# A change to a kernel

A Trainium2 kernel in raw Bass. Each change is traced through the code before it is run; then its result is given, and at the end why.

## The inputs

From the reference program:

~~~python
D_MODEL = 1024
BATCH = 1
SEQ = 256
DEPTH = 2
HEAD_DIM = 64
HEADS_PER_GROUP = 8
DILATION_GROUPS = ((128, 1), (512, 4), (2048, 16))
N_GROUPS = len(DILATION_GROUPS)
ATTN_WIDTH = N_GROUPS * HEADS_PER_GROUP * HEAD_DIM
ATTN_OUT_WIDTH = HEADS_PER_GROUP * HEAD_DIM
CONV_CH = D_MODEL
CONV_WIDTH = 31
D_FF = ((8 * D_MODEL // 3 + 255) // 256) * 256
IN_WIDTH = 3 * ATTN_WIDTH + 2 * CONV_CH + 2 * D_MODEL
ROPE_THETA = 10000.0
Q_BLOCK = 128
EPS = 1e-6
NEG = -1e30
MIX_WIDTH = D_MODEL
FOURIER_WIDTH = MIX_WIDTH // 2
N_HEADS = (MIX_WIDTH - FOURIER_WIDTH) // HEAD_DIM
N_KV_HEADS = 2
KV_GROUP = N_HEADS // N_KV_HEADS
WINDOW = 128
BLOCK = 128
D_FF_2 = 2816
CONV_WIDTH_2 = 3
Q_COLS = N_HEADS * HEAD_DIM
KV_COLS = N_KV_HEADS * HEAD_DIM
IN_COLS = FOURIER_WIDTH + Q_COLS + 2 * KV_COLS
_drawn_inputs = setup_inputs
def setup_inputs(seed=0):
    out = dict(first_inputs(seed))
    for name, value in second_inputs(seed + 1).items():
        if name != "x":
            out[name + "_2"] = value
    return out
def setup_inputs(seed=0):
    import zlib
    import numpy as np
    out = dict(_drawn_inputs(seed))
    spreads = {}
    factors = {'ffn1_norm': 3.976,
     'mix_norm': 4.738,
     'q_norm': 8.0,
     'k_norm': 8.0,
     'conv_ln_g': 3.813,
     'conv_ln_b': 3.227,
     'ffn2_norm': 4.735,
     'norm1_2': 3.7,
     'b_fourier_2': 3.787,
     'q_norm_2': 8.0,
     'k_norm_2': 8.0,
     'sink_2': 8.0,
     'g_fourier_out_2': 6.17,
     'g_attn_out_2': 5.374,
     'norm2_2': 5.554,
     'conv_b_2': 5.508}
    for name, (base, spread) in spreads.items():
        noise = np.random.default_rng([zlib.crc32(name.encode()), seed]).standard_normal(out[name].shape)
        drawn = base * np.exp(spread * noise) if base else spread * noise
        out[name] = __import__('jax').numpy.asarray(drawn.astype(out[name].dtype))
    for name, factor in factors.items():
        out[name] = (out[name] * factor).astype(out[name].dtype)
    return out
~~~

## The kernel

This version passes the check below. Parts that the changes do not touch are left out, as marked.

~~~python
import math
import numpy as np
import concourse.bass as bass
from concourse import mybir
F32 = mybir.dt.float32
F32R = mybir.dt.float32r
ALU = mybir.AluOpType
ACT = mybir.ActivationFunctionType
AX = mybir.AxisListType
P = 128
D = 1024
S = 256
KT = D // P
# ... lines 14 to 17 left out
HD = 64
HEADS = 8
GROUPS = 3
TAPS = 31
HALF = TAPS // 2
EPS = 1e-6
NEG = -1e30
TAPS_GLU, TAPS_QK, TAPS_V, TAPS_HEAD = 7, 6, 8, 16
SLOTS = 3
CW = 16 * P
UPW = 2 * HALF + S
OUT_BANKS = (6, 0, 1, 2)
OUT_BANKS2 = (0, 1, 2, 7)
QK_CHUNKS = 6
ROWS = 2 * QK_CHUNKS
# ... lines 33 to 35 left out
QK0 = GLU0 + 8
V0 = QK0 + 12
GATE0 = V0 + 2
# ... lines 39 to 52 left out
P1 = {}
P2 = {}
def _columns(table, spec):
    at = 0
# ... lines 57 to 60 left out
NP1 = _columns(P1, [("ffn1", 8), ("mix", 8), ("ffn2", 8), ("final", 8), ("glu_b", 16), ("qk_b", 24),
                    ("gate_b", 16), ("qk_g", 6), ("conv_w", 8 * TAPS), ("conv_b", 8), ("ln_g", 8),
# ... lines 63 to 65 left out
C = {}
NCONST = _columns(C, [("ident", P), ("ones", P), ("heads", P), ("rot", P), ("cos1", S), ("sin1", S),
                      ("cos2", S), ("sin2", S), ("eps", 1),
                      ("sums", 2 * HD - 2), ("mask1", 4 * S), ("mask2", 2 * S)])
# ... lines 70 to 73 left out
LN_BANK = 1
QK_ORDER = ((0, 0), (1, 0), (0, 2), (1, 2), (0, 4), (1, 4), (0, 1), (1, 1), (0, 3), (1, 3), (0, 5), (1, 5))
def qk_tile(i):
    of_k, c = QK_ORDER[i]
    return 2 * (QK_CHUNKS * of_k + c)
def qk_gain(i):
    of_k, c = QK_ORDER[i]
    return GROUPS * of_k + c // 2
def spread_at(i):
    return {8: [0], 9: [1], 10: [2], 11: [3], 12: [4], 13: [5]}.get(i, [])
def late_spread_at(t):
    return {0: [6, 7], 1: [8, 9], 2: [10], 3: [11]}.get(t, [])
def half_chunk_1(c):
    return PROJ0 <= c < FFN2_0
def half_chunk_2(c):
    return c in (B_K, B_V, B_SEQ, B_WO0 + 3, B_WO0 + 4)
class Count:
    def __init__(self, start):
        self.n = dict(start)
        self.loops = []
        self.followed = set()
    def at(self, name, ahead=0):
        v = self.n.get(name, 0) + ahead
        for reg, per in self.loops:
            if per.get(name, 0):
                v = reg * per[name] + v
        return v
    def up(self, name, k=1):
        self.n[name] = self.n.get(name, 0) + k
        self.followed.add(name)
# ... lines 104 to 106 left out
        before = dict(self.n), self.followed
# ... lines 108 to 110 left out
        before = dict(self.n), self.followed
# ... lines 112 to 116 left out
    def leave(self, before, times):
        _, per = self.loops.pop()
        before, outer = before
        wrong = {k: (self.n[k] - before.get(k, 0), per.get(k, 0)) for k in self.followed
                 if self.n[k] - before.get(k, 0) not in (0, per.get(k, 0))}
        assert not wrong, wrong
        self.followed = outer
        for k, v in per.items():
            self.n[k] = before.get(k, 0) + v * times
_FFN_LOOP = dict(hi=3, lo=3, pe=3, slot=3, load0=16, load1=16, load2=16, half=1, up=2, silu=2, prod=2,
                 hidhi=2, hid=2)
PER_FFN1 = dict(_FFN_LOOP)
PER_FFN2 = dict(_FFN_LOOP, tap0=2, conv3=2, link=2)
def _stream(chunks):
    return dict(hi=chunks, lo=chunks, pe=chunks, slot=chunks, load0=16 * chunks // 3,
                load1=16 * chunks // 3, load2=16 * chunks // 3)
def _ffns(n):
    return dict(half=n * (PAIRS - 1), up=n * JT, silu=n * JT, prod=n * JT, hidhi=n * JT, hid=n * JT,
                dpair=3 * n)
PER_LAYER1 = dict(
    _stream(CHUNKS1), **_ffns(2), x=16, sq=16, stat=4, std=4, h32=16, hhi=16, h=16, prm=1,
    bv=32, sig=8, u=8, z=12, qstat=12, qstd=2, qrstd=2, qbc=12, zg=12, turn0=6 * 64, turn1=6 * 64, rope=12, qk=12, bg=1, v=3, gate=8,
    s=16, nm=16, p=16, rd=8, pn=16, pt=16, ptc=16, o=8, yc=4, ythi=2, yth=2,
    conv=8, mu=1, cc=8, csq=4, cvar=1, cstd=1, cn=4, cs=4, cshi=4, csh=4, mix=4, mixhi=4, mixh=4,
    ssum=3, link=2 * 3 + 1 + 2 * 2 + KT * (TAPS - 1) + 12 + 2 + 4)
PER_LAYER2 = dict(
    _stream(CHUNKS2), **_ffns(1), x=8, sq=8, ssum=2, stat=2, std=2, h32=8, hhi=8, h=8, prm=1,
    z=3, zsq=3, qstat=2, qvar=2, qstd=2, qrstd=2, rot=3, rope=3, qbc=3, qk=3, v=1, s=4, nm=16, p=16, pn=8, pt=8, ptc=8,
    o=4, yc=4, asq=4, asum=1, astat=1, astd=1, uhi=2, uh=2, dft=1, ghi=4, g=4, seq=1, fhi=2, f=2, yf=2, fsum=1, fstat=1,
    fstd=1, mf=4, mixhi=4, mixh=4, wo=1, tap0=JT, conv3=JT, link=1 + 2 * 2 + 3 + 1 + 8 + 2 + 1 + 2 + 1 + 1 + JT)
class Semaphores:
    NAMES = ("const", "prmld", "gains", "xld0", "xld1", "xld2", "xld3", "load0a", "hi0a", "lo0a", "bv", "mask1", "mask2",
             "spread2", "hi", "lo", "pe", "x", "sq", "stat", "std", "h32", "hhi", "h", "prm", "silu", "prod", "hidhi", "hid",
             "half", "sig", "u", "z", "zg", "turn0", "turn1", "zsq", "qstat", "qvar", "qstd", "qrstd", "qbc", "bg", "rot",
             "rope", "qk", "v", "gate", "s", "nm", "p", "pt", "ptc", "o", "ythi", "yth", "conv", "mu", "cc", "csq", "cvar",
             "cstd", "cn", "cs", "cshi", "csh", "mix", "mixhi", "mixh", "link", "out", "up", "tap0", "dpair", "conv3",
             "uhi", "uh", "dft", "ghi", "g", "seq", "fhi", "f", "ssum", "rd", "pn", "yc", "asq", "asum", "astat", "astd",
             "yf", "fsum", "fstat", "fstd", "mf", "wo")
def build(nc, d):
    sem = {n: nc.alloc_semaphore("s_" + n) for n in Semaphores.NAMES}
    load = [nc.alloc_semaphore(f"s_load{i}") for i in range(SLOTS)]
    state = {"at": -(-nc.sbuf_base // 64) * 64}
    def sb(name, shape, dt, at=None):
        size = int(np.prod(shape[1:])) * 4
        if at is None:
            at = state["at"]
            state["at"] += -(-size // 64) * 64
        return nc.alloc_sbuf_tensor_at(name, shape, dt, offset=at)
# ... lines 165 to 171 left out
    const = sb("const", [P, C["mask1"]], F32)
    eps = const[:, C["eps"]:C["eps"] + 1]
# ... lines 174 to 178 left out
    qk_bg = sb("qk_bg", [P, 4 * QK_CHUNKS], F32)
    gate_hb = sb("gate_hb", [P, 16], F32)
    std = sb("std", [P, 2, S], F32)
    rstd = sb("rstd", [P, 2, S], F32)
    small = sb("small", [P, 96], F32)
    at_a = state["at"]
    qk = sb("qk", [P, 24, S], F32)
# ... lines 186 to 195 left out
    at_u = state["at"]
    upad = sb("upad", [P, KT, UPW], F32)
    n_hi = sb("n_hi", [P, KT, S], F32R, at_u)
    n_lo = sb("n_lo", [P, KT, S], F32R, at_u + KT * S * 4)
    yt_hi = sb("yt_hi", [P, 4, S], F32R, at_u)
    yt_lo = sb("yt_lo", [P, 4, S], F32R, at_u + 4096)
    cv = sb("cv", [P, KT, S], F32)
    gate = sb("gate", [P, 16, S], F32)
    bv = sb("bv", [P, GROUPS * 512], F32, at_u + (KT * UPW + KT * S) * 4)
    spread = sb("spread", [P, 2 * ROWS * HD], F32, at_u + (KT * UPW + KT * S) * 4 + 10240)
    at_t = state["at"]
    z = sb("z", [P, 2, S], F32)
    zsq = sb("zsq", [P, 2, S], F32)
    state["at"] += 4096
# ... lines 210 to 218 stand in the diff
    pt_sb = sb("pt_sb", [P, 2, 4, P], F32, at_t + 4096)
    sgm = sb("sgm", [P, 2, S], F32, at_t)
    f_hi = sb("f_hi", [P, 4, S], F32R, at_a)
    f_lo = sb("f_lo", [P, 4, S], F32R, at_a + 4096)
    qk2 = sb("qk2", [P, 5, S], F32, at_a + 8192)
    v2 = sb("v2", [P, 2, P], F32, at_a + 13312)
    epsv = sb("epsv", [P, S], F32, at_a + 14336)
    pt2 = sb("pt2", [P, 2, 4, P], F32, at_a + 16384)
# ... lines 227 to 230 left out
    p2 = sb("p2", [P, 2, 2, 2, S + 4], F32, at_t + 2048)
    zsq2 = sb("zsq2", [P, 2, S], F32, at_t)
    ub = sb("ub", [P, 2, 2, S + 2], F32, at_a)
    c3 = sb("c3", [P, 2, 2, S], F32, at_a + 6144)
    g_hi = sb("g_hi", [P, 2, 2, 512], F32R, at_u)
    g_lo = sb("g_lo", [P, 2, 2, 512], F32R, at_u + 8192)
    yf = sb("yf", [P, 4, S], F32, at_u + 16384)
    ysq = sb("ysq", [P, 4, S], F32, at_u + 20480)
    spread2 = sb("spread2", [P, 2, 3 * P], F32, at_u + 24576)
    assert at_u + 28672 <= at_t
    psum = nc.alloc_psum_tensor("bank", [P, 8, 512], F32)
    bank = [psum[:, i, :] for i in range(8)]
    ident = const[:, C["ident"]:C["ident"] + P]
    ones = const[:, C["ones"]:C["ones"] + P]
    heads = const[:, C["heads"]:C["heads"] + P]
    rot = const[:, C["rot"]:C["rot"] + P]
    nmx, den, rden, _, nsink = (small[:, 16 * i:16 * i + 16] for i in range(5))
    def col(table, name, i=0):
        return prm[:, table[name] + i:table[name] + i + 1]
# ... lines 250 to 252 left out
        return t.rearrange("p (i e) -> p e i", e=2)
    def evens_first(t):
        return t.rearrange("p (e i) -> p e i", e=2)
    def sp_program(sp):
        cnt = Count({})
        def chunk(c, src, half):
            sp.wait_ge(sem["lo"], cnt.up("lo"))
            w = CW // 2 if half else CW
# ... lines 261 to 271 stand in the diff
                before = cnt.enter(i, dict(lo=3))
                for k in range(3):
                    chunk(cb + k, stream[i * 3 + (layer * chunks + cb + k)], False)
                cnt.leave(before, PAIRS)
        def first_stream(stream):
            sp.wait_ge(sem["lo"], cnt.up("lo"))
            sp.dma_start(raw[:, 0, 0:CW // 2], stream[0][:, 0:CW // 2]).then_inc(sem["load0a"], 16)
            sp.dma_start(raw[:, 0, CW // 2:CW], stream[0][:, CW // 2:CW]).then_inc(load[0], 16)
            for k in range(1, 3):
                chunk(k, stream[k], False)
            with sp.Fori(0, PAIRS - 1) as i:
# ... lines 283 to 286 left out
        for l in range(L):
# ... lines 288 to 292 left out
            sp.dma_start(bv[:, :], d["bv"][l]).then_inc(sem["bv"], 16)
            if l == 0:
                sp.dma_start(mask_f[:, :, :].rearrange("p a b -> p (a b)"), d["const"][:, C["mask1"]:C["mask2"]])\
                    .then_inc(sem["mask1"], 16)
            sp.dma_start(spread[:, :], d["spread"]).then_inc(sem["bv"], 16)
            for c in range(VA0, FFN2_0):
                chunk(c, d["w1"][l * CHUNKS1 + c], half_chunk_1(c))
                i = c - QK0 - 5
                if 0 <= i < 2 * QK_CHUNKS:
                    turn_halves(i)
            ffn_stream(l, d["w1"], FFN2_0, CHUNKS1)
            cnt.end(layer, dict(lo=CHUNKS1, zg=2 * QK_CHUNKS, rope=2 * QK_CHUNKS))
        for l in range(L):
            layer = cnt.begin()
            chunk(0, d["w2"][l * CHUNKS2], half_chunk_2(0))
            if l == 0:
                sp.dma_start(mask2[:, :, :].rearrange("p a b -> p (a b)"), d["const"][:, C["mask2"]:NCONST])\
                    .then_inc(sem["mask2"], 16)
                halves = d["spread"].rearrange("p (j c) -> p j c", j=2)
                sp.dma_start(spread2[:, :, :], halves[:, :, 0:3 * P]).then_inc(sem["spread2"], 16)
# ... lines 313 to 318 left out
    def pe_program(pe):
        cnt = Count(dict(lo=SLOTS))
# ... lines 321 to 326 left out
        def take(name, k=1):
            pe.wait_ge(sem[name], cnt.up(name, k))
        def tile(part, c, i, n=P):
            return part[:, c % SLOTS, i * P:i * P + n]
        def gates_and_values(t):
            c, out = GATE0 + t, bank[GATE_BANKS[t % 2]]
            take("lo")
            late = late_spread_at(t)
            for k in range(KT):
                if k == 2 and t:
                    value_pair(t - 1)
                if k in (4, 7) and late:
                    late_spread(late.pop(0))
                for j in range(2):
                    last = mm3(out[:, j * S:(j + 1) * S], tile(hi, c, 2 * k + j), tile(lo, c, 2 * k + j),
                               h_hi[:, k, :], h_lo[:, k, :], start=(k == 0 and j == 0))
            last.then_inc(sem["pe"], 1)
        def pairs(c, out, k0, nk, a_hi, a_lo, start, ready=None, stat_after=None, by_halves=False):
            if by_halves:
                pe.wait_ge(sem["lo0a"], 1)
            else:
                take("lo")
            for k in range(nk):
# ... lines 350 to 366 left out
        def spare_products(n):
            for _ in range(n):
                mm(bank[6][:, 0:S], ones, const[:, C["cos1"]:C["cos1"] + S], start=True, stop=True)
        def summed_stat():
            take("ssum")
            pe.wait_ge(sem["const"], 16)
# ... lines 373 to 376 left out
        def down(c, first=False):
            take("lo")
            for k in range(2):
# ... lines 380 to 382 left out
                last.then_inc(sem["half" if k == 0 else "pe"], 1)
# ... lines 384 to 422 left out
        def qk_tail1(i):
            if 1 <= i <= 2 * QK_CHUNKS:
                take("z")
                m = (i - 1) % QK_CHUNKS
                if i - 1 == QK_CHUNKS:
                    pe.wait_ge(sem["qstd"], cnt.at("qstd", 1))
                w = C["sums"] + HD - 2 - 2 * m
                for j in range(2):
                    last = mm(bank[7][j * HD:(j + 1) * HD, 0:S], const[:, w:w + HD], zgsq[:, j, :], start=(m == 0),
                              stop=(m == QK_CHUNKS - 1), skip_group_check=True)
                last.then_inc(sem["qstat"], 1)
            for c in spread_at(i):
                if c == 0:
                    take("qrstd")
                if c >= 2:
                    pe.wait_ge(sem["qk"], first["qk"] + c - 1)
                for j in range(2):
                    half = slice(j * HD, (j + 1) * HD)
                    at = j * ROWS * HD + c * P
                    last = mm(bank[3 + 2 * (c % 2) + j][:, 0:S], spread[half, at:at + P], rstd[half, 0, :],
                              start=True, stop=True)
                last.then_inc(sem["qbc"], 1)
        def late_spread(c):
            if c == QK_CHUNKS:
                take("qrstd")
            pe.wait_ge(sem["qk"], first["qk"] + c)
            for j in range(2):
                at = j * ROWS * HD + (c - QK_CHUNKS) * P
                last = mm(bank[LN_BANK][:, j * S:(j + 1) * S], spread[:, at:at + P], rstd[:, 1, :], start=True, stop=True)
            last.then_inc(sem["qbc"], 1)
        def score_pair(u):
# ... lines 454 to 457 left out
            for g in range(GROUPS):
                n = S if g == 0 else P
                cols = slice(0, S) if g == 0 else slice(qt * P, (qt + 1) * P)
                for e in range(2):
                    r = slice(e * HD, (e + 1) * HD)
                    last = mm(bank[3 + e][:, at:at + n], qk[r, 4 * g + hp, qt * P:(qt + 1) * P],
                              qk[r, 12 + 4 * g + hp, cols], start=(g == 0), stop=True, skip_group_check=True)
# ... lines 465 to 476 left out
        def value_pair(u):
# ... lines 478 to 481 left out
            for b, (g, kt) in enumerate(((0, 0), (0, 1), (1, qt), (2, qt))):
                for e in range(2):
                    v = g * 512 + (2 * hp + e) * HD
                    last = mm(bank[Y_BANK][e * HD:(e + 1) * HD, qt * P:(qt + 1) * P], v_sb[:, kt, v:v + HD],
# ... lines 486 to 505 left out
        def layer1(l):
            first["qk"] = cnt.at("qk")
# ... lines 508 to 522 left out
            pe.wait_ge(sem["bv"], cnt.up("bv", 32))
# ... lines 524 to 533 left out
            pe.wait_ge(sem["qk"], first["qk"] + QK_CHUNKS)
            score_pair(0)
            for t in range(8):
                if t == 0:
                    take("v")
                if t >= 2:
                    pe.wait_ge(sem["gate"], cnt.at("gate", t - 1))
                gates_and_values(t)
                transpose_pair(t)
                if t == 3:
                    pe.wait_ge(sem["qk"], first["qk"] + 2 * QK_CHUNKS)
# ... lines 545 to 611 left out
        def head_stats(i):
            take("zsq")
            if i == 2:
                pe.wait_ge(sem["qvar"], cnt.at("qvar", 1))
# ... lines 616 to 619 left out
            if i:
                last.then_inc(sem["qstat"], 1)
        def turned(i):
            take("z")
            if i:
                pe.wait_ge(sem["rope"], first["rope"] + i)
            width = S if i == 0 else 2 * S
            at = 0 if i == 0 else 2 * i - 1
            mm(bank[6][:, 0:width], rot, zz[:, at:at + width // S, :], start=True, stop=True).then_inc(sem["rot"], 1)
        def head_norms(i):
# ... lines 630 to 634 left out
            last.then_inc(sem["qbc"], 1)
        def scores2(h):
            if h in (0, 2):
                pe.wait_ge(sem["qk"], first["qk"] + 2 + h // 2)
# ... lines 639 to 655 left out
        def values2(h):
            pe.wait_ge(sem["ptc"], cnt.at("ptc", 2 * h + 2))
            if h == 0:
                take("v")
                pe.wait_ge(sem["rope"], first["rope"] + 3)
# ... lines 661 to 827 left out
    def act_program(act):
        cnt = Count(dict(pe=SLOTS))
        now = {"x": x, "wide": sq}
        fn = nc.scalar.activation
        def take(name, k=1):
            act.wait_ge(sem[name], cnt.up(name, k))
        def split(c, half=False):
            s = c % SLOTS
            w = CW // 2 if half else CW
            act.wait_ge(load[s], cnt.up(f"load{s}", 16))
            act.wait_ge(sem["pe"], cnt.up("slot"))
            fn(hi[:, s, 0:w], raw[:, s, 0:w], ACT.Copy).then_inc(sem["hi"], 1)
        def load_sqrt():
            act.wait_ge(sem["const"], 16)
            fn(small[:, 90:91], eps, ACT.Sqrt)
        def final_norm():
# ... lines 844 to 847 left out
            act.wait_ge(sem["const"], 16)
            take("stat")
            fn(std[:, 0, :], bank[7][:, 0:S], ACT.Sqrt, scale=1.0 / D, bias=eps).then_inc(sem["std"], 1)
# ... lines 851 to 859 left out
        def projection(c0, half):
            for m in range(KT):
                split(c0 + m + 2, half(c0 + m + 2))
# ... lines 863 to 866 left out
        def scaled_std():
            load_sqrt()
            take("stat")
            fn(std[:, 0, :], bank[7][:, 0:S], ACT.Sqrt, scale=1.0 / D, bias=eps).then_inc(sem["std"], 1)
# ... lines 871 to 881 left out
        def ffn1(cb):
# ... lines 883 to 891 left out
            with act.Fori(0, PAIRS - 2) as i:
# ... lines 893 to 897 left out
                take("half")
# ... lines 899 to 913 left out
            split(c + 5)
            cnt.up("half")
            cnt.up("pe", 4)
        def qk_step1(i):
            take("pe")
            if i < 2 * QK_CHUNKS:
                src = bank[(QK0 + i) % 3]
                if i >= 3:
# ... lines 922 to 928 stand in the diff
                take("qstat")
            if i in (QK_CHUNKS, 2 * QK_CHUNKS):
                fn(std[:, 0, :], bank[7][:, 0:S], ACT.Sqrt, scale=1.0 / HD, bias=eps).then_inc(sem["qstd"], 1)
            if i < 2 * QK_CHUNKS:
                for j in range(2):
                    last = fn(zgsq[:, j, :], src[:, j * S:(j + 1) * S], ACT.Square, bias=col(P1, "qk_b", qk_tile(i) + j))
                last.then_inc(sem["z"], 1)
        def exps_pair(u):
            for e in range(2):
                take("nm")
                i = 2 * u + e
                fn(p_sb[:, e, :], p_sb[:, e, :], ACT.Exp, scale=-1.0, bias=nmx[:, i:i + 1],
                   accum_out=den[:, i:i + 1]).then_inc(sem["p"], 1)
        def normed_pair(u):
            take("rd")
            for e in range(2):
                i = 2 * u + e
                fn(p_sb[:, e, :], p_sb[:, e, :], ACT.Copy, scale=rden[:, i:i + 1]).then_inc(sem["pn"], 1)
# ... lines 947 to 953 left out
        def first_high(half):
            cols = slice(half * CW // 2, (half + 1) * CW // 2)
            if half == 0:
# ... lines 957 to 959 left out
            fn(hi[:, 0, cols], raw[:, 0, cols], ACT.Copy).then_inc(sem["hi0a" if half == 0 else "hi"], 1)
# ... lines 961 to 972 left out
        def layer1(l):
# ... lines 974 to 988 left out
            fn(std[:, 0, :], bank[7][:, 0:S], ACT.Sqrt, scale=1.0 / D, bias=eps)
            fn(small[:, 92:94], bank[6][:, 0:2], ACT.Sqrt, scale=1.0 / D, bias=eps).then_inc(sem["std"], 1)
# ... lines 991 to 997 left out
            for t in range(8):
# ... lines 999 to 1001 left out
                if t >= 2:
                    act.wait_ge(sem["u"], cnt.at("u", t - 1))
                fn(sgm[:, t % 2, :], bank[c % 3][:, S:2 * S], ACT.Sigmoid, bias=col(P1, "glu_b", 8 + t))\
                    .then_inc(sem["sig"], 1)
            take("u", 8)
            take("bg")
            for i in range(2 * QK_CHUNKS + 2):
                split(QK0 + i + 2)
                qk_step1(i)
            take("rope", 3)
            take("v", 3)
            take("qk", QK_CHUNKS)
            cnt.up("qk", QK_CHUNKS)
            for t in range(8):
                exps_pair(t)
                normed_pair(t)
                split(GATE0 + t + 2, half_chunk_1(GATE0 + t + 2))
                if t:
                    take("o")
                    if t % 2 == 0:
                        y_copy(t // 2 - 1)
                take("pe")
                for j in range(2):
                    last = fn(gate[:, 2 * t + j, :], bank[GATE_BANKS[t % 2]][:, j * S:(j + 1) * S], ACT.Tanh, scale=0.5,
                              bias=gate_hb[:, 2 * t + j:2 * t + j + 1])
                last.then_inc(sem["gate"], 1)
# ... lines 1028 to 1039 left out
            fn(std[:, 0, :], bank[LN_BANK][:, 0:S], ACT.Sqrt, scale=1.0 / D, bias=eps).then_inc(sem["cstd"], 1)
            def norm_silu(p):
                take("cn")
                for j in range(2):
                    t = 2 * p + j
                    last = fn(cv[:, t, :], sq[:, t, :], ACT.Silu, scale=col(P1, "ln_g", t), bias=col(P1, "ln_b", t))
# ... lines 1046 to 1071 left out
        def tap0(u, at):
            take("up")
            for e in range(2):
                last = fn(c3[:, u, e, :], ub[:, u, e, 0:S], ACT.Identity, scale=at(4 * e), bias=at(4 * e + 3))
# ... lines 1076 to 1079 left out
        def ffn2(cb):
            split(cb + 2)
            scaled_std()
            tap0(0, lambda q: col(P2, "conv", q))
# ... lines 1084 to 1086 left out
            tap0(1, lambda q: col(P2, "conv", 8 + q))
            silu2(1)
            cnt.up("pe", 2)
            with act.Fori(0, PAIRS - 2) as i:
                before = cnt.enter(i, PER_FFN2)
                def at(u):
                    return lambda q: prm[:, bass.ds(i * 16 + (P2["conv"] + 16 + 8 * u + q), 1)]
# ... lines 1094 to 1100 left out
                take("half")
# ... lines 1102 to 1107 left out
            tap0(0, lambda q: col(P2, "conv", 16 * (PAIRS - 1) + q))
# ... lines 1109 to 1112 left out
            tap0(1, lambda q: col(P2, "conv", 16 * (PAIRS - 1) + 8 + q))
# ... lines 1114 to 1117 left out
            cnt.up("half")
# ... lines 1119 to 1121 left out
        def head_inputs(i):
            take("pe")
            nt, at = (1, 0) if i == 0 else (2, 2 * i - 1)
            src = two(bank[i])[:, 0:nt, :]
            fn(zsq2[:, 0:nt, :], src, ACT.Square).then_inc(sem["zsq"], 1)
            fn(zz[:, at:at + nt, :], src, ACT.Copy, scale=col(P2, "k_g" if i == 0 else "q_g")).then_inc(sem["z"], 1)
        def head_std(i):
            take("qvar")
            fn(std[:, i, :], std[:, i, :], ACT.Sqrt).then_inc(sem["qstd"], 1)
        def exps2(h):
            for i in range(4):
                take("nm")
                at = 4 * h + i
                src = p2[:, h % 2, i // 2, i % 2, 0:S + 1]
                fn(src, src, ACT.Exp, scale=-1.0, bias=nmx[:, at:at + 1], accum_out=den[:, at:at + 1]).then_inc(sem["p"], 1)
# ... lines 1137 to 1145 left out
        def dft_high(st, part):
            src = bank[st] if part == 0 else bank[(2, 7)[st]]
            fn(g_hi[:, st, part, :], src[:, :], ACT.Copy, scale=small[:, 94 + st:95 + st]).then_inc(sem["ghi"], 1)
        def mix_high(tiles, src):
            for b in range(2):
                take("mf")
                high_part(h_hi[:, tiles + 2 * b:tiles + 2 * b + 2, :], src[:, 2 * b:2 * b + 2, :], "mixhi")
        def layer2():
# ... lines 1154 to 1160 left out
            fn(small[:, 92:94], bank[4][:, 0:2], ACT.Sqrt, scale=1.0 / D, bias=eps).then_inc(sem["std"], 1)
# ... lines 1162 to 1209 left out
            fn(std[:, 0, :], bank[3][:, 0:S], ACT.Sqrt, scale=1.0 / 512, bias=eps).then_inc(sem["astd"], 1)
            mix_high(4, ya)
            take("pe")
            for b in range(2):
                for j in range(2):
                    m = 2 * b + j
                    last = fn(yf[:, m, :], bank[(2, 7)[b]][:, j * S:(j + 1) * S], ACT.Identity, bias=col(P2, "four_b", m))
# ... lines 1217 to 1219 left out
            fn(std[:, 1, :], bank[4][:, 0:S], ACT.Sqrt, scale=1.0 / 512, bias=eps).then_inc(sem["fstd"], 1)
# ... lines 1221 to 1232 left out
        act.dma_start(prm[:, 0:KT], d["prm"][:, P1["ffn1"]:P1["ffn1"] + KT]).then_inc(sem["gains"], 16)
# ... lines 1234 to 1236 left out
        act.dma_start(const[:, :], d["const"][:, 0:C["mask1"]]).then_inc(sem["const"], 16)
# ... lines 1238 to 1249 left out
    def dve_program(v):
        cnt = Count(dict(pe=SLOTS))
# ... lines 1252 to 1254 left out
        def take(name, k=1):
            v.wait_ge(sem[name], cnt.up(name, k))
        def pe_after(c):
            return start["pe"] + (c + 1)
        def link(ins):
            ins.then_inc(sem["link"], 1)
            v.wait_ge(sem["link"], cnt.up("link"))
        def split(c, half=False):
            s = c % SLOTS
            w = CW // 2 if half else CW
            take("hi")
            v.tensor_tensor(lo[:, s, 0:w], raw[:, s, 0:w], hi[:, s, 0:w].bitcast(F32), ALU.subtract)\
                .then_inc(sem["lo"], 1)
# ... lines 1268 to 1272 left out
        def final_norm(last_layer):
            cnt.up("sq", 4)
            take("std")
            link(v.reciprocal(rstd[:, 0, :], std[:, 0, :]))
            for p in range(4):
                for t in (2 * p, 2 * p + 1):
                    out, src, scale = x[:, t, :], x[:, t, :], rstd[:, 0, :]
                    if last_layer:
                        out, src, scale = natural(sq[:, t, :]), evens_first(src), evens_first(scale)
                    last = v.scalar_tensor_tensor(out, src, col(P1, "final", t), scale, ALU.mult, ALU.mult)
                last.then_inc(sem["x"], 1)
        def gain_of(table, gain, t):
# ... lines 1285 to 1287 left out
            return col(table, gain, t)
        def scale_x(p, table, gain):
            take("x")
            for j in range(2):
                t = 2 * p + j
                last = v.tensor_scalar(now["wide"][:, t, :], now["x"][:, t, :], gain_of(table, gain, t), None, ALU.mult)
# ... lines 1294 to 1297 left out
        def summed_squares():
            take("sq", 4)
            link(v.tensor_tensor(xsq[:, 0:4, :], xsq[:, 0:4, :], xsq[:, 4:8, :], ALU.add))
            link(v.tensor_tensor(xsq[:, 0:2, :], xsq[:, 0:2, :], xsq[:, 2:4, :], ALU.add))
            v.tensor_tensor(xsq[:, 0, :], xsq[:, 0, :], xsq[:, 1, :], ALU.add).then_inc(sem["ssum"], 1)
        def scaled_rstd():
            take("std")
            link(v.reciprocal(rstd[:, 0, :], std[:, 0, :]))
        def up(u, c, out):
            v.wait_ge(sem["pe"], c)
            v.tensor_tensor(out, two(bank[u][:, :]), rstd[:, 0, :].unsqueeze(1).broadcast_to([P, 2, S]), ALU.mult)\
                .then_inc(sem["up"], 1)
        def product(u, value_of):
            take("silu")
            v.tensor_tensor(prod_t[:, u, :], silu_t[:, u, :], value_of[:, u, 1, :], ALU.mult).then_inc(sem["prod"], 1)
# ... lines 1313 to 1318 left out
        def add_to_x(b, p, factor):
            part = now["x"][:, 2 * p:2 * p + 2, :]
            v.scalar_tensor_tensor(part, two(bank[b][:, :]), factor, part, ALU.mult, ALU.add).then_inc(sem["x"], 1)
# ... lines 1322 to 1345 left out
        def projection(c0, half, factor, table, gain):
            for m in range(KT):
                split(c0 + m + 2, half(c0 + m + 2))
# ... lines 1349 to 1355 left out
        def ffn1(cb, gain=None):
# ... lines 1357 to 1383 left out
            split(c + 3)
            last_hidden(0)
            up(1, pe_after(c + 1), up_t[:, 1, :, :])
            product(1, up_t)
            last_hidden(1)
            split(c + 4)
            if gain:
                scaled_residual(c + 3, 0.5, P1, gain)
# ... lines 1392 to 1403 stand in the diff
            v.wait_ge(sem["rope"], roped["rope"] + c + 1)
            t = qk[:, qk_tile(c):qk_tile(c) + 2, :]
            norm_of = two(bank[LN_BANK]) if late else psum[:, 3 + 2 * (c % 2):5 + 2 * (c % 2), 0:S]
            v.tensor_tensor(t, norm_of, t, ALU.mult).then_inc(sem["qk"], 1)
        def scaled_min(u):
            for e in range(2):
                take("s")
                i = 2 * u + e
                v.tensor_tensor_reduce(p_sb[:, e, :], bank[3 + e][:, :], mask_f[:, u % 2, :], -(HD ** -0.5), 3e38,
                                       ALU.add, ALU.min, nmx[:, i:i + 1]).then_inc(sem["nm"], 1)
        def inverse_sums(u):
            take("p", 2)
            v.reciprocal(rden[:, 2 * u:2 * u + 2], den[:, 2 * u:2 * u + 2]).then_inc(sem["rd"], 1)
        def conv_taps(u_done):
            for q in range(4):
                v.wait_ge(sem["u"], u_done + (2 * q + 2))
                before = [None, None]
                for k in range(TAPS):
                    for j in range(2):
                        t = 2 * q + j
                        src = upad[:, t, k:k + S]
                        w = col(P1, "conv_w", t * TAPS + k)
                        if k == 0:
                            ins = v.tensor_scalar(cv[:, t, :], src, w, col(P1, "conv_b", t), ALU.mult, ALU.add)
                        else:
                            v.wait_ge(sem["link"], before[j])
                            ins = v.scalar_tensor_tensor(cv[:, t, :], src, w, cv[:, t, :], ALU.mult, ALU.add)
                        if k < TAPS - 1:
                            ins.then_inc(sem["link"], 1)
                            before[j] = cnt.up("link")
# ... lines 1434 to 1436 left out
        def add_values(g, c, scale=None):
            v.wait_ge(sem["pe"], pe_after(c))
            for st in range(2):
                out, psum_v = v_sb[:, st, g * 512:(g + 1) * 512], bank[V_BANKS[g][st]][:, :]
                if scale is None:
                    last = v.tensor_tensor(out, psum_v, bv[:, g * 512:(g + 1) * 512], ALU.add)
                else:
                    last = v.scalar_tensor_tensor(out, psum_v, scale[:, st:st + 1], bv[:, g * 512:(g + 1) * 512],
                                                  ALU.mult, ALU.add)
            last.then_inc(sem["v"], 1)
        def first_low(half):
            cols = slice(half * CW // 2, (half + 1) * CW // 2)
            if half == 0:
# ... lines 1450 to 1452 left out
            v.tensor_tensor(lo[:, 0, cols], raw[:, 0, cols], hi[:, 0, cols].bitcast(F32), ALU.subtract)\
                .then_inc(sem["lo0a" if half == 0 else "lo"], 1)
        def first_inputs():
            def arrived(p):
                v.wait_ge(sem[f"xld{p}"], 16)
                v.sem_inc(sem["x"], 1)
                scale_x(p, P1, "ffn1")
# ... lines 1460 to 1475 left out
        def layer1(l):
# ... lines 1477 to 1479 left out
            else:
# ... lines 1481 to 1483 left out
                prepare(P1, "ffn1")
            roped["rope"] = cnt.at("rope")
# ... lines 1486 to 1489 left out
            take("std")
            link(v.reciprocal(small[:, 94:96], small[:, 92:94]))
            link(v.reciprocal(rstd[:, 0, :], std[:, 0, :]))
            split(VA0 + 4)
            take("bv", 32)
            add_values(0, VA0 + 1, small[:, 94:96])
            for p in range(4):
                n32 = sq[:, 2 * p:2 * p + 2, :]
                v.tensor_tensor(n32, n32, rstd[:, 0, :].unsqueeze(1).broadcast_to([P, 2, S]), ALU.mult)\
# ... lines 1499 to 1503 left out
            add_values(1, VA0 + 3, small[:, 94:96])
            v.memset(upad[:, :, 0:HALF], 0.0)
            v.memset(upad[:, :, HALF + S:UPW], 0.0)
# ... lines 1507 to 1509 left out
            def some_taps(n):
                for _ in range(n):
                    next(conv, None)
            for t in range(8):
                c = GLU0 + t
                split(c + 2)
                take("sig")
                v.scalar_tensor_tensor(natural(upad[:, t, HALF:HALF + S]), evens_first(bank[c % 3][:, 0:S]),
                                       col(P1, "glu_b", t), evens_first(sgm[:, t % 2, :]), ALU.add, ALU.mult)\
                    .then_inc(sem["u"], 1)
                if t == 1:
                    for g in range(2 * GROUPS):
                        b = P1["qk_b"] + 4 * g
                        v.tensor_scalar(qk_bg[:, 4 * g:4 * g + 4], prm[:, b:b + 4], col(P1, "qk_g", g), None, ALU.mult)
                    v.tensor_scalar(gate_hb[:, :], prm[:, P1["gate_b"]:P1["gate_b"] + 16], 0.5, None, ALU.mult)\
# ... lines 1525 to 1554 stand in the diff
                    some_taps(3)
                inverse_sums(t)
                for c in late_spread_at(t):
                    some_taps(3)
                    qk_scale(c, True)
                some_taps(TAPS_HEAD - 3 * len(late_spread_at(t)) if t < 6 else 8 * TAPS)
            split(GATE0 + 9, half_chunk_1(GATE0 + 9))
            take("mu")
            for t in range(KT):
                v.scalar_tensor_tensor(evens_first(sq[:, t, :]), natural(bank[LN_BANK][:, 0:S]), -1.0 / D,
                                       natural(cv[:, t, :]), ALU.mult, ALU.add).then_inc(sem["cc"], 1)
            for b in range(2):
                take("ythi")
                low_part(yt_lo[:, 2 * b:2 * b + 2, :], y_t[:, 2 * b:2 * b + 2, :], yt_hi[:, 2 * b:2 * b + 2, :], "yth")
            split(PROJ0 + 2, True)
            take("gate", 8)
            link(v.tensor_scalar(gate[:, 8:16, :], gate[:, 8:16, :], 1.0, None, ALU.add))
            take("cstd")
            link(v.reciprocal(rstd[:, 0, :], std[:, 0, :]))
            def normed(p):
                for j in range(2):
                    last = v.tensor_tensor(sq[:, 2 * p + j, :], sq[:, 2 * p + j, :], rstd[:, 0, :], ALU.mult)
# ... lines 1577 to 1594 left out
            for p in range(4):
# ... lines 1596 to 1601 left out
                v.scalar_tensor_tensor(t1[:, :, :], gate[:, 2 * p:2 * p + 2, :], 1.0, two(a[:, :]), ALU.add, ALU.mult)
                for j in range(2):
                    last = v.scalar_tensor_tensor(t2[:, j, :], b[:, j * S:(j + 1) * S], col(P1, "proj_b", 2 * p + j),
                                                  gate[:, 8 + 2 * p + j, :], ALU.add, ALU.mult)
                link(last)
                v.tensor_tensor(sq[:, 2 * p:2 * p + 2, :], t1[:, :, :], t2[:, :, :], ALU.add).then_inc(sem["mix"], 1)
            mix_low(3)
            projection(WOUT0, half_chunk_1, 0.5, P1, "ffn2")
# ... lines 1610 to 1612 left out
        def conv3(u, at):
            take("tap0")
            for e in range(2):
                last = v.scalar_tensor_tensor(c3[:, u, e, :], ub[:, u, e, 1:S + 1], at(4 * e + 1), c3[:, u, e, :],
                                              ALU.mult, ALU.add)
            link(last)
            for e in range(2):
                last = v.scalar_tensor_tensor(c3[:, u, e, :], ub[:, u, e, 2:S + 2], at(4 * e + 2), c3[:, u, e, :],
                                              ALU.mult, ALU.add)
            last.then_inc(sem["conv3"], 1)
        def ffn2(cb):
# ... lines 1624 to 1626 left out
            link(v.memset(ub[:, :, :, S + 1:S + 2], 0.0))
# ... lines 1628 to 1630 left out
            conv3(0, lambda q: col(P2, "conv", q))
# ... lines 1632 to 1634 left out
            conv3(1, lambda q: col(P2, "conv", 8 + q))
# ... lines 1636 to 1639 left out
                def at(u):
                    return lambda q: prm[:, bass.ds(i * 16 + (P2["conv"] + 16 + 8 * u + q), 1)]
# ... lines 1642 to 1657 left out
            conv3(0, lambda q: col(P2, "conv", 16 * (PAIRS - 1) + q))
# ... lines 1659 to 1662 left out
            conv3(1, lambda q: col(P2, "conv", 16 * (PAIRS - 1) + 8 + q))
# ... lines 1664 to 1673 left out
        def rope2(i):
            take("rot")
            nt, at = (1, 0) if i == 0 else (2, 2 * i - 1)
            c2, s2 = (const[:, C[n]:C[n] + S].unsqueeze(1).broadcast_to([P, nt, S]) for n in ("cos2", "sin2"))
            v.tensor_tensor(r1[:, 0:nt, :], zz[:, at:at + nt, :], c2, ALU.mult)
            link(v.tensor_tensor(r2[:, 0:nt, :], two(bank[6])[:, 0:nt, :], s2, ALU.mult))
            v.tensor_tensor(head_tiles(i), r1[:, 0:nt, :], r2[:, 0:nt, :], ALU.add).then_inc(sem["rope"], 1)
        def head_tiles(i):
            return qk2[:, 4:5, :] if i == 0 else qk2[:, 2 * i - 2:2 * i, :]
        def head_var(i):
            take("qstat")
            v.scalar_tensor_tensor(std[:, i, :], bank[7][:, 0:S], 1.0 / HD, epsv[:, :], ALU.mult, ALU.add)\
                .then_inc(sem["qvar"], 1)
        def head_rstd(i):
            take("qstd")
            v.reciprocal(rstd[:, i, :], std[:, i, :]).then_inc(sem["qrstd"], 1)
        def head_scale(i):
            take("qbc")
            v.wait_ge(sem["rope"], roped["rope"] + i + 1)
            t = head_tiles(i)
            v.tensor_tensor(t, two(bank[(5, 4, 7)[i]])[:, 0:1 if i == 0 else 2, :], t, ALU.mult).then_inc(sem["qk"], 1)
        def scaled_min2(h):
            take("s")
            for i in range(4):
# ... lines 1698 to 1701 left out
                v.tensor_tensor_reduce(p[:, 0:S], bank[3 + e][:, qt * S:(qt + 1) * S], mask2[:, qt, :], -(HD ** -0.5),
                                       nsink[:, head:head + 1], ALU.add, ALU.min, nmx[:, at:at + 1]).then_inc(sem["nm"], 1)
        def normed2(h, qt):
            take("p", 2)
            at = 4 * h + 2 * qt
            link(v.reciprocal(rden[:, at:at + 2], den[:, at:at + 2]))
            for e in range(2):
                p = p2[:, h % 2, qt, e, 0:S]
                last = v.tensor_scalar(p, p, rden[:, at + e:at + e + 1], None, ALU.mult)
            last.then_inc(sem["pn"], 1)
        def dft_low(st, part):
            take("ghi")
            src = bank[st] if part == 0 else bank[(2, 7)[st]]
            v.scalar_tensor_tensor(g_lo[:, st, part, :], src[:, :], small[:, 94 + st:95 + st],
                                   g_hi[:, st, part, :].bitcast(F32), ALU.mult, ALU.subtract).then_inc(sem["g"], 1)
        def summed_four(t, name):
            link(v.tensor_tensor(t[:, 0:2, :], t[:, 0:2, :], t[:, 2:4, :], ALU.add))
            v.tensor_tensor(t[:, 0, :], t[:, 0, :], t[:, 1, :], ALU.add).then_inc(sem[name], 1)
        def mix_half(i, src, gain, tiles):
            link(v.reciprocal(rstd[:, i, :], std[:, i, :]))
            for b in range(2):
                for t in (2 * b, 2 * b + 1):
                    last = v.scalar_tensor_tensor(src[:, t, :], src[:, t, :], col(P2, gain, t), rstd[:, i, :], ALU.mult, ALU.mult)
                last.then_inc(sem["mf"], 1)
            for b in range(2):
                take("mixhi")
                low_part(h_lo[:, tiles + 2 * b:tiles + 2 * b + 2, :], src[:, 2 * b:2 * b + 2, :],
# ... lines 1729 to 1732 left out
        def layer2(l):
            start["pe"] = cnt.at("pe")
            roped["rope"] = cnt.at("rope")
            v.tensor_copy(prm[:, 0:NP2], prm_all[:, L * NP1 + l * NP2:L * NP1 + (l + 1) * NP2]).then_inc(sem["prm"], 1)
            take("prm")
            link(v.tensor_scalar(nsink[:, 0:HEADS], prm[:, P2["sink"]:P2["sink"] + HEADS], -1.0, None, ALU.mult))
# ... lines 1739 to 1741 left out
            take("std")
# ... lines 1743 to 1828 left out
    with nc.Block() as block:
        @block.sync
        def _(sp):
            sp_program(sp)
            sp.wait_ge(sem["x"], 4 + L * (PER_LAYER1["x"] + PER_LAYER2["x"]))
            sp.dma_start(d["out"], sq[:, :, :]).then_inc(sem["out"], 16)
            sp.wait_ge(sem["out"], 16)
# ... lines 1836 to 1865 left out
def _constants():
# ... lines 1867 to 1871 left out
    rot = np.zeros((P, P), np.float32)
# ... lines 1873 to 1878 left out
    cos, sin = np.cos(ang).T[i % (HD // 2)], np.sin(ang).T[i % (HD // 2)]
# ... lines 1880 to 1889 left out
        at = C["mask1"] + qt * 2 * S
        c[:, at:at + 2 * S] = np.where(np.concatenate(valid, axis=1), 0, NEG)
        q = (qt * P + i)[:, None]
        at = C["mask2"] + qt * S
# ... lines 1894 to 1897 left out
def _spread():
    half = np.zeros((HD, ROWS * HD), np.float32)
# ... lines 1900 to 1905 left out
def _layout(i):
    w1, bv, prm = [], [], []
# ... lines 1908 to 1967 left out
    return dict(x=x, w1=np.stack(w1), w2=np.stack(w2), bv=np.stack(bv), prm=np.concatenate(prm, axis=1),
                const=_constants(), spread=_spread())
# ... lines 1970 to 1980 left out
~~~

## The check

Each version is built for the chip and then run in the instruction-level simulator with its race detector on. The run must end, and the outputs must be finite and agree with the reference within bounds. A version can fail by a data race, a semaphore race, a deadlock, NaN or inf, wrong values, a read of memory that it has not written, or a refusal by the build. The simulator fills memory that was never written with NaN and refuses most reads of bytes that still belong to an earlier tile.

## Change 1, to the kernel above

~~~diff
--- before.py
+++ after.py
@@ -210,9 +210,8 @@
     y_t = sb("y_t", [P, 4, S], F32, state["at"])
     t1 = sb("t1", [P, 2, S], F32)
     t2 = sb("t2", [P, 2, S], F32)
-    zg = sb("zg", [P, 3, 2, S], F32, at_t)
-    zgsq = sb("zgsq", [P, 2, S], F32, at_t + 6144)
-    zr = sb("zr", [P, 2, 2, S], F32, at_t + 8192)
+    zt = sb("zt", [P, 3, 2, 2, S], F32, at_t)
+    zgsq = sb("zgsq", [P, 2, S], F32, at_u + (KT * UPW + KT * S) * 4 + 6144)
     last_hi = sb("last_hi", [P, 2, S], F32R, at_t)
     last_lo = sb("last_lo", [P, 2, S], F32R, at_t + 2048)
     p_sb = sb("p_sb", [P, 2, 2 * S], F32, at_t)
@@ -261,11 +260,11 @@
             sp.dma_start(raw[:, c % SLOTS, 0:w], src[:, 0:w]).then_inc(load[c % SLOTS], 16)
         def turn_halves(i):
             sp.wait_ge(sem["zg"], cnt.up("zg"))
-            if i >= 2:
-                sp.wait_ge(sem["rope"], cnt.at("rope", i - 1))
+            if i >= 3:
+                sp.wait_ge(sem["rope"], cnt.at("rope", i - 2))
             for r in range(0, P, HD // 2):
                 f = r ^ (HD // 2)
-                sp.dma_start(zr[r:r + HD // 2, i % 2, :, :], zg[f:f + HD // 2, i % 3, :, :])\
+                sp.dma_start(zt[r:r + HD // 2, i % 3, 1, :, :], zt[f:f + HD // 2, i % 3, 0, :, :])\
                     .then_inc(sem[f"turn{i % 2}"], 16)
         def ffn_stream(layer, stream, cb, chunks):
             with sp.Fori(0, PAIRS) as i:
@@ -922,7 +921,7 @@
                     take("rope")
                 for j in range(2):
                     t = qk_tile(i) + j
-                    last = fn(zg[:, i % 3, j, :], src[:, j * S:(j + 1) * S], ACT.Identity, scale=col(P1, "qk_g", qk_gain(i)),
+                    last = fn(zt[:, i % 3, 0, j, :], src[:, j * S:(j + 1) * S], ACT.Identity, scale=col(P1, "qk_g", qk_gain(i)),
                               bias=qk_bg[:, t:t + 1])
                 last.then_inc(sem["zg"], 1)
             if 1 <= i <= 2 * QK_CHUNKS:
@@ -1392,12 +1391,12 @@
             else:
                 residual(c + 3, 0.5)
             split(c + 5)
-        def rope1(i, cos, sin):
+        def rope1(i, turns):
             take(f"turn{i % 2}", 64)
-            v.tensor_tensor(zg[:, i % 3, :, :], zg[:, i % 3, :, :], cos, ALU.mult)
-            link(v.tensor_tensor(zr[:, i % 2, :, :], zr[:, i % 2, :, :], sin, ALU.mult))
+            both = zt[:, i % 3, :, :, :]
+            link(v.tensor_tensor(both, both, turns, ALU.mult))
             t = qk_tile(i)
-            v.tensor_tensor(qk[:, t:t + 2, :], zg[:, i % 3, :, :], zr[:, i % 2, :, :], ALU.add)\
+            v.tensor_tensor(qk[:, t:t + 2, :], zt[:, i % 3, 0, :, :], zt[:, i % 3, 1, :, :], ALU.add)\
                 .then_inc(sem["rope"], 1)
         def qk_scale(c, late=False):
             take("qbc")
@@ -1525,30 +1524,36 @@
                         .then_inc(sem["bg"], 1)
                 if t >= 2:
                     some_taps(TAPS_GLU)
-            c1, s1 = const[:, C["cos1"]:C["cos1"] + S], const[:, C["sin1"]:C["sin1"] + S]
-            c1, s1 = (t.unsqueeze(1).broadcast_to([P, 2, S]) for t in (c1, s1))
-            def qk_at(i):
-                if 2 <= i < 2 * QK_CHUNKS + 2:
-                    rope1(i - 2, c1, s1)
-                if i in (QK_CHUNKS + 1, 2 * QK_CHUNKS + 1):
-                    take("qstd")
-                    v.reciprocal(rstd[:, i // (2 * QK_CHUNKS), :], std[:, 0, :]).then_inc(sem["qrstd"], 1)
+            turns = const[:, C["cos1"]:C["cos1"] + 2 * S].rearrange("p (h s) -> p h s", h=2)
+            turns = turns.unsqueeze(2).broadcast_to([P, 2, 2, S])
+            def key_rstd(batch):
+                take("qstd")
+                v.reciprocal(rstd[:, batch, :], std[:, 0, :]).then_inc(sem["qrstd"], 1)
+            for i in range(12):
+                split(QK0 + i + 2)
+                if i >= 2:
+                    rope1(i - 2, turns)
+                if i == QK_CHUNKS + 1:
+                    key_rstd(0)
                 for c in spread_at(i - 1):
                     qk_scale(c)
-            for i in range(12):
-                split(QK0 + i + 2)
-                qk_at(i)
                 some_taps(TAPS_QK)
-            for j in range(2):
-                split(V0 + j + 2)
-                qk_at(12 + j)
-                some_taps(TAPS_V)
-            for c in spread_at(13):
+            split(V0 + 2)
+            rope1(10, turns)
+            for c in spread_at(11):
                 qk_scale(c)
-            add_values(2, V0 + 1)
+            some_taps(TAPS_V)
+            split(V0 + 3)
+            for c in spread_at(12) + spread_at(13):
+                qk_scale(c)
+            rope1(11, turns)
             v.wait_ge(sem["mask1"], 16)
             for t in range(8):
                 scaled_min(t)
+                if t == 0:
+                    key_rstd(1)
+                    add_values(2, V0 + 1)
+                    some_taps(TAPS_V - 3)
                 if t:
                     split(GATE0 + t + 1, half_chunk_1(GATE0 + t + 1))
                 else:
~~~

### Trace

1. Hunks in order.
 - Hunk 1: `zg` and `zr` become `zt` [P,3,2,2,S] at `at_t`; `zgsq` moves to `at_u + (KT*UPW + KT*S)*4 + 6144`.
 - Hunk 2: in `turn_halves`, the wait changes from `i >= 2`, `cnt.at("rope", i - 1)` to `i >= 3`, `cnt.at("rope", i - 2)`. The copy goes from half 0 to half 1 of `zt` slot i%3. The semaphore is still `turn{i % 2}`.
 - Hunk 3: ACT writes `zt[:, i % 3, 0, j, :]`.
 - Hunk 4: `rope1` does one multiply over both halves, then the add.
 - Hunk 5: the DVE loop is unrolled; `rope1(11)` follows scales 4 and 5; `key_rstd(1)` and `add_values(2, V0 + 1)` follow `scaled_min(0)`; tap counts move.

2. Space. `zt` takes 3·2·2·256·4 = 12288 bytes. The old set ended at 8192 + 4096 = 12288, so the footprint at `at_t` is equal. `upad` is 8·286·4 = 9152 and `cv` 8192, so the new `zgsq` lies at `at_u` + 23488 to 25536. `bv` fills the 6144 bytes just before it, and `spread` starts 10240 past the start of `bv`, so neither is hit.

3. Does the new `zgsq` hit `gate`? With `gate` allocated after `cv`, it starts where `bv` starts, so `zgsq` covers `gate` tiles 6 and 7. These are written by ACT at t = 3. The last reader of `zgsq` is `qk_tail1(12)` on PE, whose `qstat` ACT takes in `qk_step1(12)` before the gate loop. That closes it. `spread2` (24576 to 27648) overlaps too, but it is loaded in the `w2` loop, after every `w1` layer. Other tiles in the left-out allocation lines cannot be judged.

4. Operands of `rope1`. `both` is [P,2,2,S]. `turns` takes `cos1` and `sin1`, which are adjacent in `C`, as [P,2,S], and broadcasts over the pair index with step 0. Half 0 meets cos and half 1 meets sin, both operands in SBUF with three free dimensions. The `link` wait stands between the multiply and the add. Values agree with the old form.

5. Data reuse of slots. For i = 3, `turn_halves(3)` waits rope ≥ 1, so `rope1(0)`, the last user of slot 0, is done. For i = 7 it waits rope ≥ 5, which is `rope1(4)`, slot 1, the same slot as 7. For i = 11 it waits rope ≥ 9, which is `rope1(8)`, slot 2. ACT's rewrite of half 0 is held by its `take("rope")` from i = 3. The buffer rotation of three is therefore sound as far as memory goes.

6. Does the looser wait also protect the semaphore, which still rotates by two? Transfers i−2 and i share `turn{i % 2}`, and `rope1` does `take(f"turn{i % 2}", 64)`. Before the change, `turn_halves(2)` waited rope ≥ 1, meaning `rope1(0)` had already passed its wait on `turn0` ≥ 64. Now `turn_halves(2)` has no rope wait; its only explicit wait is zg ≥ 3.

7. Can another chain keep `turn_halves(2)` behind `rope1(0)`? SP issues it after `chunk(QK0 + 7)`, which waits for the low part of chunk QK0 + 4. On DVE, iteration i = 2 runs `split(QK0 + i + 2)`, that is QK0 + 4, and only then `rope1(0)`. So SP can be released just before DVE reaches the wait. The third zg comes from `qk_step1(2)`; ACT's `take("rope")` there applies only under `if i >= 3`. PE's chunk QK0 + 2 needs the low part from DVE iteration 0. None of these passes through `rope1(0)`.

8. Could the completion of `turn_halves(0)` be implied instead? Its four DMAs of 16 are issued when SP passes chunk QK0 + 5, and `rope1(0)` is the wait that observes them. Issue order on SP does not help. The Trainium skill (DMA: Bandwidth & Descriptors) says completion is not FIFO per issuing engine. It also warns that when DMAs in flight share a semaphore, a later one's early increments can fill an earlier wait's count. So `turn0` ≥ 64 can be reached with part of the count from `turn_halves(2)` while some copy of `turn_halves(0)` is still moving.

9. Middle and last trips. For i = 7 the rope wait is 5, so `rope1(5)`, the waiter on the same `turn1`, need not have run. DVE at iteration 7 does `split(QK0 + 9)`, which frees SP's chunk QK0 + 12 and then `turn_halves(7)`, before `rope1(5)`. ACT's zg for 7 needs only rope ≥ 5. For i = 11 the wait is 9, while `rope1(9)` is the tenth. The hole repeats from i = 2 to 11. If the early count is taken, `rope1` also reads half 1 before its copy lands, a data race that follows from the same wait.

10. The DVE order at the tail: does it deadlock? Scales: iterations 9, 10 and 11 do c = 0, 1 and 2, then 3 after `rope1(10)`, then 4 and 5. PE's c = 5 waits for four scales, which are complete. Six scales release `score_pair(0)`, which gives `s`, so `scaled_min(0)` proceeds. The first six of `QK_ORDER` give tiles 0, 4, 8, 12, 16, 20 and their neighbours; `rope1(11)` touches 22 and 23 only, so its later place is harmless.

11. `key_rstd(1)` waits the second `qstd`, produced in `qk_step1(12)` before ACT's `take("v", 3)`. `add_values(2)` waits the second V chunk, which precedes scores on PE as far as printed lines show. PE's `take("v")` and ACT's `take("v", 3)` then open, and neither is needed by `scaled_min(0)`. `late_spread(6)` takes `qrstd` after that. No cycle appears. `V_BANKS` is left out, so its bank overlap with scores cannot be settled here.

12. Weighing. Layout, operands, slot reuse and the reordered tail hold on the printed lines. The relaxed wait in `turn_halves` leaves two transfers in flight on one two-way semaphore with no order to the wait on the earlier one. This is structural from the first i = 2 of layer 0, and a race detector should meet it there. Actual stale data is less certain than the ambiguous wait itself, since turn 0 is normally long finished. The forecast is a semaphore race on `turn0`, with a data race on `zt` as second.

Verdict before the run: it fails with a semaphore race (chance of passing: 8 in 100).

### Result

The version failed with a semaphore race.

~~~text
SemaphoreRace: SP (I-215) increments semaphore 134:s_turn0 from 64 to 80 and is not ordered after DVE (I-13441)'s wait for it >= 64, which can be met by SP (I-201) (incremented it to 16), SP (I-202) (incremented it to 32), SP (I-203) (incremented it to 48), SP (I-204) (incremented it to 64) and also by SP (I-202) (incremented it to 32), SP (I-203) (incremented it to 48), SP (I-204) (incremented it to 64) and this update: on hardware the wait may pass after either.
~~~

## Trying a fix

Steps 6 to 9 found this fault. SP (I-215), from `turn_halves(2)`, raises `s_turn0` from 64 to 80 unordered against DVE (I-13441), the wait for 64 in `rope1(0)`. A repair needs one semaphore per rotating slot, so `turn2` joins and both sides index by `i % 3`.

~~~diff
--- before.py
+++ after.py
@@ -136,5 +136,5 @@
 PER_LAYER1 = dict(
     _stream(CHUNKS1), **_ffns(2), x=16, sq=16, stat=4, std=4, h32=16, hhi=16, h=16, prm=1,
-    bv=32, sig=8, u=8, z=12, qstat=12, qstd=2, qrstd=2, qbc=12, zg=12, turn0=6 * 64, turn1=6 * 64, rope=12, qk=12, bg=1, v=3, gate=8,
+    bv=32, sig=8, u=8, z=12, qstat=12, qstd=2, qrstd=2, qbc=12, zg=12, turn0=4 * 64, turn1=4 * 64, turn2=4 * 64, rope=12, qk=12, bg=1, v=3, gate=8,
     s=16, nm=16, p=16, rd=8, pn=16, pt=16, ptc=16, o=8, yc=4, ythi=2, yth=2,
     conv=8, mu=1, cc=8, csq=4, cvar=1, cstd=1, cn=4, cs=4, cshi=4, csh=4, mix=4, mixhi=4, mixh=4,
@@ -148,5 +148,5 @@
     NAMES = ("const", "prmld", "gains", "xld0", "xld1", "xld2", "xld3", "load0a", "hi0a", "lo0a", "bv", "mask1", "mask2",
              "spread2", "hi", "lo", "pe", "x", "sq", "stat", "std", "h32", "hhi", "h", "prm", "silu", "prod", "hidhi", "hid",
-             "half", "sig", "u", "z", "zg", "turn0", "turn1", "zsq", "qstat", "qvar", "qstd", "qrstd", "qbc", "bg", "rot",
+             "half", "sig", "u", "z", "zg", "turn0", "turn1", "turn2", "zsq", "qstat", "qvar", "qstd", "qrstd", "qbc", "bg", "rot",
              "rope", "qk", "v", "gate", "s", "nm", "p", "pt", "ptc", "o", "ythi", "yth", "conv", "mu", "cc", "csq", "cvar",
              "cstd", "cn", "cs", "cshi", "csh", "mix", "mixhi", "mixh", "link", "out", "up", "tap0", "dpair", "conv3",
@@ -266,5 +266,5 @@
                 f = r ^ (HD // 2)
                 sp.dma_start(zt[r:r + HD // 2, i % 3, 1, :, :], zt[f:f + HD // 2, i % 3, 0, :, :])\
-                    .then_inc(sem[f"turn{i % 2}"], 16)
+                    .then_inc(sem[f"turn{i % 3}"], 16)
         def ffn_stream(layer, stream, cb, chunks):
             with sp.Fori(0, PAIRS) as i:
@@ -1393,5 +1393,5 @@
             split(c + 5)
         def rope1(i, turns):
-            take(f"turn{i % 2}", 64)
+            take(f"turn{i % 3}", 64)
             both = zt[:, i % 3, :, :, :]
             link(v.tensor_tensor(both, both, turns, ALU.mult))
~~~

Transfer i now shares a semaphore only with transfer i - 3, and its rope wait of i - 2 means that `rope1(i - 3)` has passed its wait for 64. Twelve transfers give each of three semaphores four rounds, 4 * 64 a layer, which the table now states. One more semaphore should fit in the 256 on the core, of which some are reserved. The remaining risk is a left-out use of the turn counts, or a bank overlap of `V_BANKS` in the reordered tail. Chance of passing: 83 in 100.

The patched version passed the check.

The pass confirms the change with a third semaphore, reordered tail included; the patched version was not run on a chip. It cures the fault and keeps the looser wait, at the price of one more semaphore. "A repair needs one semaphore per rotating slot" is too strong: two semaphores with the old wait, `i >= 2` and `cnt.at("rope", i - 1)`, would order them too, at the cost of the looser wait. No run tested the moved `zgsq` or the tail alone.

## Why change 1 failed

The message rests on this rule: an increment that a wait did not count must be ordered after that wait, or after the increments that it counted. The Trainium skill's page on DMA agrees, warning that early increments of a later DMA can fill an earlier wait's count, so a chip could read a half that has not landed. Before the change, the wait for rope i - 1 put each transfer behind the wait on the one two earlier.

The trace in hindsight. Steps 6 to 8 decided it: the looser wait, the missing chain through `rope1(0)`, and a count filled by the later transfer. Step 11 rested on left-out lines for the V chunk's place before the scores and for `V_BANKS`. The failing run stopped before it could judge the tail; the patched version keeps that tail as the change wrote it and passed, so neither a deadlock nor a bank race showed there. The second fault named in step 12, `rope1` reading half 1 of `zt` early, follows from the same wait, and the patched version closes it.

To carry over. When a buffer's rotation is deepened and the reuse wait is relaxed to match, check that the increments of each later transfer are still ordered after the wait on the earlier one sharing its semaphore, or after the increments which that wait counts. Rotating the semaphores by the same depth as the buffer is one way to keep that order.
